# A change to a kernel

A Trainium2 kernel in raw Bass. Each change is traced through the code before it is run; then its result is given, and at the end why.

## The inputs

From the reference program:

~~~python
D_MODEL = 1024
BATCH = 1
SEQ = 512
DEPTH = 2
N_MIXERS = 3
D_FF = 2816
LN_EPS = 1e-5
ALPHA = (2 * DEPTH) ** 0.25
BETA = (8 * DEPTH) ** -0.25
GRID_W = 64
NA_HEADS = 16
NA_HEAD_DIM = D_MODEL // NA_HEADS
NA_ROWS = 8
NA_COLS = 16
NA_QB = 16
HGRN_HEAD_DIM = 128
HGRN_HEADS = D_MODEL // HGRN_HEAD_DIM
HGRN_CHUNK = 64
S5_GROUP_CH = 16
S5_STATE = 64
S5_GROUPS = D_MODEL // S5_GROUP_CH
S5_GROUP_BLOCK = 16
N_NA_LAYERS = (DEPTH + N_MIXERS - 1) // N_MIXERS
N_HGRN_LAYERS = (DEPTH + N_MIXERS - 2) // N_MIXERS
N_S5_LAYERS = (DEPTH + N_MIXERS - 3) // N_MIXERS
kernel_name = 'hybrid_na_hgrn2_s5_macaron_deepnorm_encoder'
_drawn_inputs = setup_inputs
def setup_inputs(seed: int = 0) -> dict:
    key = jax.random.key(seed)
    ks = jax.random.split(key, 24)
    d = D_MODEL
    def nrm(k, shape, s):
        return jax.random.normal(k, shape, jnp.float32) * s
    s5_shape = (N_S5_LAYERS, 2, S5_GROUPS, S5_STATE)
    n_idx = jnp.arange(S5_STATE, dtype=jnp.float32)
    return {
        'x': nrm(ks[0], (BATCH, SEQ, d), 1.0),
        'c': nrm(ks[1], (BATCH, d), 1.0),
        'ada_w': nrm(ks[2], (DEPTH, d, 9 * d), d ** -0.5),
        'ada_b': nrm(ks[3], (DEPTH, 9 * d), 0.01),
        'ln_g': 1.0 + nrm(ks[4], (DEPTH, 3, d), 0.01),
        'ln_b': nrm(ks[5], (DEPTH, 3, d), 0.01),
        'ffn_w_in': nrm(ks[6], (DEPTH, 2, d, 2 * D_FF), d ** -0.5),
        'ffn_w_out': nrm(ks[7], (DEPTH, 2, D_FF, d), BETA * D_FF ** -0.5),
        'na_w_qkv': nrm(ks[8], (N_NA_LAYERS, d, 3 * d), d ** -0.5),
        'na_rpb': nrm(ks[9], (N_NA_LAYERS, NA_HEADS, 2 * NA_ROWS - 1, 2 * NA_COLS - 1), 0.1),
        'na_w_out': nrm(ks[10], (N_NA_LAYERS, d, d), BETA * d ** -0.5),
        'hgrn_w_in': nrm(ks[11], (N_HGRN_LAYERS, d, 5 * d), d ** -0.5),
        'hgrn_lb_logits': nrm(ks[12], (2, DEPTH, d), 0.1),
        'hgrn_norm_g': 1.0 + nrm(ks[13], (N_HGRN_LAYERS, d), 0.01),
        'hgrn_w_out': nrm(ks[14], (N_HGRN_LAYERS, d, d), BETA * d ** -0.5),
        's5_a_re': -0.5 + nrm(ks[15], s5_shape, 0.01),
        's5_a_im': math.pi * n_idx + nrm(ks[16], s5_shape, 0.01),
        's5_log_dt': jax.random.uniform(ks[17], (N_S5_LAYERS, 2, S5_GROUPS), jnp.float32, math.log(1e-3), math.log(1e-1)),
        's5_b_re': nrm(ks[18], (N_S5_LAYERS, S5_GROUPS, S5_STATE, S5_GROUP_CH), (2 * S5_GROUP_CH) ** -0.5),
        's5_b_im': nrm(ks[19], (N_S5_LAYERS, S5_GROUPS, S5_STATE, S5_GROUP_CH), (2 * S5_GROUP_CH) ** -0.5),
        's5_c_re': nrm(ks[20], (N_S5_LAYERS, S5_GROUPS, S5_GROUP_CH, S5_STATE), S5_STATE ** -0.5),
        's5_c_im': nrm(ks[21], (N_S5_LAYERS, S5_GROUPS, S5_GROUP_CH, S5_STATE), S5_STATE ** -0.5),
        's5_d': nrm(ks[22], (N_S5_LAYERS, d), 1.0),
        's5_w_out': nrm(ks[23], (N_S5_LAYERS, d, 2 * d), BETA * d ** -0.5),
    }
def setup_inputs(seed=0):
    import zlib
    import numpy as np
    out = dict(_drawn_inputs(seed))
    spreads = {}
    factors = {'ada_b': 7.337, 'na_rpb': 8.0, 'hgrn_lb_logits': 8.0, 'hgrn_norm_g': 8.0}
    for name, (base, spread) in spreads.items():
        noise = np.random.default_rng([zlib.crc32(name.encode()), seed]).standard_normal(out[name].shape)
        drawn = base * np.exp(spread * noise) if base else spread * noise
        out[name] = jnp.asarray(drawn.astype(out[name].dtype))
    for name, factor in factors.items():
        out[name] = (out[name] * factor).astype(out[name].dtype)
    return out
~~~

## The kernel

This version passes the check below. Parts that the changes do not touch are left out, as marked.

~~~python
from contextlib import ExitStack
import concourse.bass as bass
from concourse import mybir
class Phase:
    def __init__(self, kind, iters, body, kt, ffn=None, layer=None, sub=None, half=None, tile0=0, mixer=None, last=False,
                 per_tile=1, ln=None):
        self.kind, self.iters, self.body, self.kt = kind, iters, body, kt
        self.ffn, self.layer, self.sub, self.half, self.tile0 = ffn, layer, sub, half, tile0
        self.mixer, self.last, self.per_tile, self.ln = mixer, last, per_tile, ln
        self.ada = None
class AdaRide:
    def __init__(self, n, ride0, layer, half0, start=0):
        self.n, self.ride0, self.layer, self.half0, self.start = n, ride0, layer, half0, start
P = 128
# ... lines 15 to 22 left out
T = 512
D = 1024
KT = D // P
F = 2816
FT = F // P
LAYERS = 2
# ... lines 29 to 38 left out
KEYS = ROWS * KW
# ... lines 40 to 47 left out
HG_BANK = [0, 1, 2, 0, 1]
MIX_OUT_BANK = [[0, 1, 2, 4], [5, 0, 1, 2]]
CH = 64
NCH = T // CH
HALF_PAIRS = [12, 10]
NLN = 6
PIPELINED = ("na", "hg")
DVE_CENTRED = 4
FIN_ACT = [2, 5, 7]
FIN_DVE = [0, 1, 3, 4, 6]
FIN_LAST = 7
FIN_BANK = [0, 1, 2, 3, 5, 6, 7, 4]
# ... lines 60 to 65 stand in the diff
BOOT_K0 = [0, 4, 6, 8]
BOOT_DVE = [8, 7, 7]
BOOT_BASE = [0, 7, 13]
BOOT_Q = 3
BOOT_STEPS = 19
X_BANK = [4, 5, 3]
class Semaphores:
    def __init__(self, sem):
        self.w_hi_done = sem("w_hi_done")
        self.w_lo_done = sem("w_lo_done")
        self.unit_done = sem("unit_done")
        self.pair_free = sem("pair_free")
        self.silu_done = sem("silu_done")
        self.g32_done = sem("g32_done")
# ... lines 80 to 85 stand in the diff
        self.zeroed = sem("zeroed")
        self.stat_done = sem("stat_done")
        self.mean_taken = sem("mean_taken")
        self.mean_spread = sem("mean_spread")
        self.mean_copied = sem("mean_copied")
        self.tok_done = sem("tok_done")
        self.var_done = sem("var_done")
        self.sd_done = sem("sd_done")
        self.rstd_spread = sem("rstd_spread")
        self.rstd_done = sem("rstd_done")
        self.cent_done = sem("cent_done")
        self.pool_cent_done = sem("pool_cent_done")
        self.norm_done = sem("norm_done")
        self.h_hi_done = sem("h_hi_done")
# ... lines 100 to 191 left out
def plan_phases():
    phases = []
    def add(**k):
# ... lines 195 to 215 left out
    for n, ph in enumerate(phases):
        ph.n = n
        ph.u0, ph.p0, ph.y0, ph.t0 = unit, pair, otile, stat
        ph.uses, ph.last_user = list(uses), list(last_user)
# ... lines 220 to 231 left out
def build(nc, x_in, c_in, ada_w, ada_b, ln_g, ln_b, ffn_w_in, ffn_w_out, na_w_qkv, na_rpb, na_w_out,
# ... lines 233 to 235 left out
    with ctx:
        def sb(name, shape, dt=F32, where=ctx):
            return where.enter_context(nc.sbuf_tensor(name, shape, dt))
        sb("lead", [P, 96])
        x = sb("x", [P, KT, T])
        h_hi = sb("h_hi", [P, KT, T], F32R)
        h_lo = sb("h_lo", [P, KT, T], F32R)
        raw = [sb(f"raw{s}", [P, KT, P]) for s in range(4)]
        w_hi = [sb(f"w_hi{s}", [P, KT, P], F32R) for s in range(4)]
        w_lo = [sb(f"w_lo{s}", [P, KT, P], F32R) for s in range(4)]
        zt = [sb(f"zt{i}", [P, T]) for i in range(2)]
        sq = sb("sq", [P, T])
# ... lines 248 to 250 left out
        tok = sb("tok", [P, 4, T // P])
        h32 = [sb(f"h32_{i}", [P, T]) for i in range(2)]
        ident = sb("ident", [P, P])
# ... lines 254 to 262 left out
        A = sb("A", [P, NLN, KT])
        B = sb("B", [P, NLN, KT])
# ... lines 265 to 290 left out
        with reg:
# ... lines 292 to 298 left out
            bias = [sb(f"bias{i}", [P, 3, KEYS], where=reg) for i in range(2)]
# ... lines 300 to 346 left out
        ps = ctx.enter_context(nc.psum_tensor("ps", [P, 8, 512], F32))
        flat = ps[:].rearrange("p b n -> p (b n)")
        S = Semaphores(lambda name: ctx.enter_context(nc.semaphore(name)))
# ... lines 350 to 380 left out
        def drive(eng, convert, finish, end, after, ride=None, tail=None, gather=None):
            for n, ph in enumerate(phases):
# ... lines 383 to 395 left out
                first = 1
                if ph.kind in PIPELINED:
                    steps(1)
                    steps(2)
                    first = 3
                if ph.ada is not None and ph.ada.start == 1:
                    steps(1)
                    first = 2
# ... lines 404 to 431 left out
        def _(sp):
            def load(ph, i, s):
                slot_free(sp, S.w_lo_done, ph, i, s)
                if ph.kind == "hg" and s == 4 and isinstance(i, int):
                    sp.wait_ge(S.unit_done, ph.u0)
# ... lines 437 to 453 left out
            def boot_load(q, row):
                k0, k1 = BOOT_K0[q], BOOT_K0[q + 1]
                src = ada[0, row, :, 0:2 * D].rearrange("p (m c) -> p m c", m=2)[:, :, k0 * P:k1 * P]
# ... lines 457 to 465 left out
                sp.dma_start(dst.rearrange("p (m c) -> p m c", m=2), src).then_inc(S.boot_loaded[b], 16)
# ... lines 467 to 494 left out
            for n, ph in enumerate(phases):
                if ph.kind == "na":
                    sp.wait_ge(S.tab_in, 16)
                    sp.wait_ge(S.unit_done, ph.u0)
                    tab_loads(0)
                if ph is phases[-1]:
                    sp.wait_ge(S.g_ready, phases[n - 1].p0 + 2 * phases[n - 1].iters)
                with sp.Fori(1, ph.iters) as i:
                    for s in range(ph.body):
                        load(ph, i, s)
                        if ph.ada is not None:
# ... lines 506 to 509 left out
                for s in range(4):
                    if nxt is not None and s < nxt.body:
                        load(nxt, 0, s)
                    if nxt is not None and nxt.ada is not None and nxt.ada.start == 0:
                        ada_loads(nxt, 0, s)
                if nxt is not None and nxt.body == 5:
                    load(nxt, 0, 4)
            for h in range(2):
                for dst, src in ((last_gain(h), ln_g), (last_shift(h), ln_b)):
                    row = src[LAYERS - 1, 2:3, h * HM:(h + 1) * HM]
                    sp.dma_start(dst, row.to_broadcast([P, HM])).then_inc(S.fin_in, 16)
# ... lines 521 to 525 left out
        def _(act):
            def convert(ph, i, s):
                act.wait_ge(S.w_loaded[s], lot(ph, i, s))
                slot_free(act, S.unit_done, ph, i, s)
                nc.scalar.activation(w_hi[s][:, 0:ph.kt, :], raw[s][:, 0:ph.kt, :], ACT.Copy).then_inc(S.w_hi_done, 1)
            def finish(ph, i, s):
                if ph.kind == "in" and s % 2 == 1:
                    pair = ph.p0 + s // 2 + i * 2
                    act.wait_ge(S.unit_done, unit_of(ph, i, s) + 1)
                    act.wait_ge(S.pair_free, pair + 1)
                    nc.scalar.activation(s_tmp[s // 2][:], ps[:, s - 1, :], ACT.Silu).then_inc(S.silu_done, 1)
# ... lines 537 to 545 stand in the diff
                    if s == 0:
                        act.wait_ge(S.unit_done, unit_of(ph, i, s) + 1)
                        if not (isinstance(i, int) and i == 0):
                            act.wait_ge(S.s_mm, i * 2)
                        nc.scalar.activation(q_sb[:, ::-1, ::-1].rearrange("p c r -> p r c"), ps[:, 0, :].rearrange("p (r c) -> p r c", r=ROWS),
                                             ACT.Copy, scale=HD ** -0.5).then_inc(S.q_ready, 1)
                        if not (isinstance(i, int) and i == 0):
                            keys_turned(i - 1)
# ... lines 554 to 568 left out
            def hgrn_step(ph, i, s):
                later = not (isinstance(i, int) and i == 0)
                bank = ps[:, HG_BANK[s], :]
                if s in (0, 1):
# ... lines 573 to 575 left out
                    nc.scalar.activation(f_sig[s][:], bank, ACT.Sigmoid).then_inc(S.ev_done, 1)
# ... lines 577 to 580 left out
                if s == 2:
# ... lines 582 to 585 left out
                    nc.scalar.activation(v_raw[:], bank, ACT.Copy).then_inc(S.ev_done, 1)
                    for d in range(2):
# ... lines 588 to 592 left out
                        nc.scalar.activation(lg[d][:], lg[d][:], ACT.Exp, scale=-1.0).then_inc(S.e2_done, 1)
                if s == 3:
# ... lines 595 to 599 left out
                    nc.scalar.activation(q_sig[:], bank, ACT.Sigmoid).then_inc(S.ev_done, 1)
# ... lines 601 to 604 left out
                if s == 4:
# ... lines 606 to 609 left out
                    nc.scalar.activation(gt_sig[:], bank, ACT.Sigmoid).then_inc(S.ev_done, 1)
# ... lines 611 to 631 left out
            def root(j, heads_gated):
# ... lines 633 to 636 left out
                nc.scalar.activation(hstat[:, 1], hstat[:, 0], ACT.Ln, bias=eps_col[:], scale=1.0 / P).then_inc(S.lnv_done, 1)
                act.wait_ge(S.lnv_done, j + 1)
                nc.scalar.activation(hstat[:, 1], hstat[:, 1], ACT.Exp, scale=-0.5).then_inc(S.hrstd_done, 1)
            def exponent(j, hp):
                act.wait_ge(S.neg_done, j * 2 + hp + 1)
                for cb in range(CB):
                    ins = nc.scalar.activation(p_sb[hp][:, cb], p_sb[hp][:, cb], ACT.Exp,
                                               bias=p_neg[hp][:, cb:cb + 1], accum_out=p_sum[hp][:, cb:cb + 1])
# ... lines 645 to 662 left out
            def make_h(n):
                def high(k):
                    act.wait_ge(S.norm_done, n * KT + k + 1)
                    nc.scalar.activation(h_hi[:, k, :], x[:, k, :], ACT.Identity, bias=B[:, n, k:k + 1],
                                         scale=A[:, n, k:k + 1]).then_inc(S.h_hi_done, 1)
                def whole(k):
                    if n * KT + k >= 2:
# ... lines 670 to 676 stand in the diff
                high(2)
                for k in range(3, KT):
                    high(k)
                    whole(k - 1)
                whole(KT - 1)
            def after(ph, nxt):
                if ph.kind != "out" or not ph.last:
                    return
                n = ph.ln
                if nxt is not None and nxt.body > 3:
                    convert(nxt, 0, 3)
                act.wait_ge(S.var_done, n + 1)
                nc.scalar.activation(tok[:, 2], tok[:, 2], ACT.Sqrt).then_inc(S.sd_done, 1)
                if n < NLN - 1:
                    act.wait_ge(S.mean_spread, n + 1)
                    act.wait_ge(S.cent_done, DVE_CENTRED * n + 1)
                    nc.scalar.activation(mean[:], ps[:, 6, :], ACT.Copy).then_inc(S.mean_copied, 1)
                    make_h(n + 1)
                else:
                    act.wait_ge(S.shift_done, 1)
                    for h in FIN_ACT:
                        act.wait_ge(S.fin_mm, FIN_TURNED[h])
                        nc.scalar.activation(out_half(h), ps[:, FIN_BANK[h], :], ACT.Identity, bias=tok[:, 1, h // 2:h // 2 + 1],
                                             scale=tok[:, 3, h // 2:h // 2 + 1]).then_inc(S.fin_scaled, 1)
            def x_across(k):
                act.wait_ge(S.xt_mm, k + 1)
                nc.scalar.activation(x[:, k, :], ps[:, X_BANK[k % 3], :], ACT.Copy, scale=ALPHA).then_inc(S.xt_done, 1)
            def boot_h(q):
                ks = range(BOOT_K0[q], BOOT_K0[q + 1])
                act.wait_ge(S.xt_done, ks[-1] + 1)
                for k in ks:
                    act.wait_ge(S.norm_done, k + 1)
                    nc.scalar.activation(h_hi[:, k, :], x[:, k, :], ACT.Identity, bias=B[:, 0, k:k + 1],
                                         scale=A[:, 0, k:k + 1]).then_inc(S.h_hi_done, 1)
                for k in ks:
                    if k >= 2:
                        act.wait_ge(S.h_ready, k - 1)
                    nc.scalar.activation(h32[k % 2][:], x[:, k, :], ACT.Identity, bias=B[:, 0, k:k + 1],
                                         scale=A[:, 0, k:k + 1]).then_inc(S.h32_done, 1)
# ... lines 716 to 733 left out
        def _(dve):
# ... lines 735 to 739 left out
            def convert(ph, i, s):
                dve.wait_ge(S.w_hi_done, unit_of(ph, i, s) + 1)
                nc.vector.tensor_tensor(w_lo[s][:, 0:ph.kt, :], raw[s][:, 0:ph.kt, :], w_hi[s][:, 0:ph.kt, :].bitcast(F32),
                                        ALU.subtract).then_inc(S.w_lo_done, 1)
            def finish(ph, i, s):
                if ph.kind == "in" and s % 2 == 1:
# ... lines 746 to 748 left out
                    nc.vector.tensor_tensor(g32[par][:], s_tmp[par][:], ps[:, s, :], ALU.mult).then_inc(S.pair_free, 1)
                    dve.wait_ge(S.pair_free, pair + 3)
                    nc.vector.tensor_scalar(g_hi[:, bass.ds(i * 2 + par, 1)], g32[par][:], 1.0, None, ALU.mult).then_inc(S.g_hi_done, 1)
                    dve.wait_ge(S.g_hi_done, pair + 1)
                    nc.vector.tensor_tensor(g_lo[:, bass.ds(i * 2 + par, 1)], g32[par][:],
                                            g_hi[:, bass.ds(i * 2 + par, 1)].bitcast(F32), ALU.subtract).then_inc(S.g_ready, 1)
                if ph.kind == "out" and s % ph.per_tile == ph.per_tile - 1:
# ... lines 756 to 758 left out
                    m = M[:, ph.ln, :]
                    bank = MIX_OUT_BANK[i][s] if ph.mixer is not None else 4 + j % 2
                    xo = x[:, bass.ds(tile, 1)]
                    if not ph.last:
                        if ph.ln > 0:
                            dve.wait_ge(S.x_ready, KT * ph.ln)
                        nc.vector.scalar_tensor_tensor(out=xo, in0=ps[:, bank, :], scalar=m[:, bass.ds(tile, 1)], in1=xo,
                                                       op0=ALU.mult, op1=ALU.add).then_inc(S.y_read, 1)
                    else:
                        if ph.ffn is None:
# ... lines 769 to 776 stand in the diff
                        elif 1 <= tile < KT - 1:
                            add_square(ph, tile - 1)
                if ph.kind == "na":
                    later = not (isinstance(i, int) and i == 0)
                    if s == 0 and later:
                        attend_0(i - 1)
                    if s == 1:
                        dve.wait_ge(S.unit_done, unit_of(ph, i, s) + 1)
# ... lines 785 to 794 left out
            def add_square(ph, tile):
                dve.wait_ge(S.zeroed, 2 * (ph.ln + 1))
                dve.wait_ge(S.qsum_done, tile + ph.t0 + 2)
                dve.wait_ge(S.sq_done, tile + ph.ln * KT + 1)
                nc.vector.tensor_tensor(qsum[:], qsum[:], sq[:], ALU.add).then_inc(S.qsum_done, 1)
# ... lines 800 to 809 left out
            def add_bias(j, hp):
# ... lines 811 to 823 left out
                nc.vector.tensor_scalar(p_neg[hp][:], p_max[hp][:], -1.0, None, ALU.mult).then_inc(S.neg_done, 1)
# ... lines 825 to 832 left out
            def attended(j):
# ... lines 834 to 837 left out
                nc.vector.tensor_scalar(ona_hi[:, bass.ds(j, 1)], zt[0][:], 1.0, None, ALU.mult).then_inc(S.o_hi_done, 1)
# ... lines 839 to 948 left out
            def normed(j):
                dve.wait_ge(S.hrstd_done, j + 1)
                blocks = lambda a: a.rearrange("p (b c) -> p b c", c=P)
# ... lines 952 to 954 left out
            def gated(j):
# ... lines 956 to 960 left out
                nc.vector.tensor_scalar(ohg_hi[:, bass.ds(j, 1)], on[:], 1.0, None, ALU.mult).then_inc(S.hhi_done, 1)
# ... lines 962 to 964 left out
            def ada_steps(slot, steps, k, w, row, last, arrived, free, width=HM):
                dve.wait_ge(*arrived)
                if k == 0:
                    if not (isinstance(slot, int) and slot == 0):
                        dve.wait_ge(S.acc_out_ready, slot)
                    nc.vector.tensor_scalar(acc[:, 0:width], w, c_silu[:, row:row + 1], None, ALU.mult).then_inc(S.ada_step, 1)
                    return
                dve.wait_ge(S.ada_step, steps + k)
                if k < last:
                    nc.vector.scalar_tensor_tensor(out=acc[:, 0:width], in0=w, scalar=c_silu[:, row:row + 1], in1=acc[:, 0:width],
                                                   op0=ALU.mult, op1=ALU.add).then_inc(S.ada_step, 1)
                    return
                if free is not None:
                    dve.wait_ge(*free)
                nc.vector.scalar_tensor_tensor(out=acc_out[:, 0:width], in0=w, scalar=c_silu[:, row:row + 1], in1=acc[:, 0:width],
                                               op0=ALU.mult, op1=ALU.add).then_inc(S.acc_out_ready, 1)
            def ride_ada(ph, i, s):
                ride = i + ph.ada.ride0
                free = (S.ada_reduced, BOOT_Q) if isinstance(ride, int) and ride == 0 else (S.squares_turned, ride)
# ... lines 984 to 994 left out
            def sum_ride(ph, i):
# ... lines 996 to 1003 left out
                nc.vector.tensor_reduce(ride_sums[:].rearrange("p i c m -> p i (c m)")[:, bass.ds(i - ph.ada.start, 1)],
                                        squares[:].rearrange("p (i n s) -> p i n s", i=1, s=SQ), AX.X, ALU.add).then_inc(S.ride_summed, 1)
            def take_mods(ph):
# ... lines 1007 to 1010 left out
                nc.vector.tensor_tensor(mods[:, layer].rearrange("p a b -> p (a b)")[:, c0:c1], ps[:, ROW_BANK, 0:n * HT],
                                        vec[:, layer, c0:c1], ALU.add).then_inc(S.mods_taken, 1)
                dve.wait_ge(S.mods_taken, ph.ada.n + 1)
            def boot_columns(q):
# ... lines 1015 to 1019 left out
                nc.vector.tensor_copy(B[:, 0, c], mods[:, 0, 0, c]).then_inc(S.norm_done, BOOT_K0[q + 1] - BOOT_K0[q])
            def columns(n, layer, sub):
# ... lines 1022 to 1026 left out
                col(nc.vector.tensor_scalar(t, sc, 1.0, None, ALU.add))
                col(nc.vector.tensor_tensor(A[:, n], g, t, ALU.mult))
                col(nc.vector.tensor_tensor(t, b, t, ALU.mult))
                col(nc.vector.tensor_tensor(B[:, n], t, sh, ALU.add))
            def scale(n, layer, sub):
                col(nc.vector.tensor_scalar(M[:, n], mods[:, layer, 3 * sub + 2], 1.0 if sub == 1 else 0.5, None, ALU.mult))
            def low_parts(n, k):
                dve.wait_ge(S.h32_done, n * KT + k + 1)
                nc.vector.tensor_tensor(h_lo[:, k, :], h32[k % 2][:], h_hi[:, k, :].bitcast(F32), ALU.subtract).then_inc(S.h_ready, 1)
            def after(ph, nxt):
                if ph.ada is not None:
                    take_mods(ph)
                    if ph.n == 0:
                        scale(0, 0, 0)
                    if ph.n == 2:
                        columns(1, 0, 1)
                        scale(1, 0, 1)
                        columns(2, 0, 2)
                        scale(2, 0, 2)
                    if ph.n == 7:
                        columns(3, 1, 0)
                        scale(3, 1, 0)
                    if ph.n == 8:
                        columns(4, 1, 1)
                        scale(4, 1, 1)
                    if ph.n == 11:
                        columns(5, 1, 2)
                        scale(5, 1, 2)
                if ph.kind != "out" or not ph.last:
                    return
                n = ph.ln
                def centre(k):
                    nc.vector.tensor_tensor(x[:, k, :], x[:, k, :], ps[:, 6, :], ALU.subtract).then_inc(S.cent_done, 1)
                def normalise(k):
                    if k < DVE_CENTRED:
                        dve.wait_ge(S.cent_done, DVE_CENTRED * n + k + 1)
                    else:
                        dve.wait_ge(S.pool_cent_done, (KT - DVE_CENTRED) * n + k - DVE_CENTRED + 1)
                    nc.vector.tensor_tensor(x[:, k, :], x[:, k, :], ps[:, 7, :], ALU.mult).then_inc(S.norm_done, 1)
                blocks = T // P
                dve.wait_ge(S.stat_done, 2 * n + 1)
                nc.vector.tensor_copy(tok[:, 0], ps[:, 6, 0:blocks]).then_inc(S.mean_taken, 1)
                dve.wait_ge(S.mean_taken, n + 1)
                nc.vector.tensor_tensor(tok[:, 1], tok[:, 0], tok[:, 0], ALU.mult).then_inc(S.tok_done, 1)
                dve.wait_ge(S.tok_done, 2 * n + 1)
                dve.wait_ge(S.stat_done, 2 * n + 2)
                nc.vector.scalar_tensor_tensor(out=tok[:, 2], in0=ps[:, 7, 0:blocks], scalar=EPS, in1=tok[:, 1],
                                               op0=ALU.add, op1=ALU.subtract).then_inc(S.tok_done, 1)
                dve.wait_ge(S.tok_done, 2 * n + 2)
                nc.vector.tensor_scalar(tok[:, 2], tok[:, 2], EPS, None, ALU.max).then_inc(S.var_done, 1)
                dve.wait_ge(S.sd_done, n + 1)
                nc.vector.reciprocal(tok[:, 3], tok[:, 2]).then_inc(S.rstd_done, 1)
                if n == NLN - 1:
                    finished()
                    return
# ... lines 1082 to 1089 stand in the diff
                    normalise(k)
                if nxt is not None and nxt.body > 3:
                    convert(nxt, 0, 3)
                for k in range(DVE_CENTRED, KT):
                    normalise(k)
                    low_parts(n + 1, k - DVE_CENTRED)
                for k in range(KT - DVE_CENTRED, KT - 2):
# ... lines 1097 to 1099 left out
            def finished():
                dve.wait_ge(S.rstd_done, NLN)
                nc.vector.scalar_tensor_tensor(out=tok[:, 1], in0=tok[:, 0], scalar=-1.0, in1=tok[:, 3],
                                               op0=ALU.mult, op1=ALU.mult).then_inc(S.shift_done, 1)
                dve.wait_ge(S.fin_in, 16 * 4)
                for m, h in enumerate(FIN_DVE):
                    dve.wait_ge(S.fin_mm, FIN_TURNED[h])
                    nc.vector.scalar_tensor_tensor(out=out_half(h), in0=ps[:, FIN_BANK[h], :], scalar=tok[:, 0, h // 2:h // 2 + 1],
                                                   in1=last_gain(h), op0=ALU.subtract, op1=ALU.mult).then_inc(S.fin_centred, 1)
                    dve.wait_ge(S.fin_centred, m + 1)
                    nc.vector.scalar_tensor_tensor(out=out_half(h), in0=out_half(h), scalar=tok[:, 3, h // 2:h // 2 + 1],
                                                   in1=last_shift(h), op0=ALU.mult, op1=ALU.add).then_inc(S.fin_ready[h], 1)
                h = FIN_LAST
                dve.wait_ge(S.fin_ready[h], 1)
                nc.vector.tensor_tensor(out_half(h), out_half(h), last_shift(h), ALU.add).then_inc(S.fin_ready[h], 1)
            nc.vector.memset(one[:], 1.0).then_inc(S.const_done, 1)
            nc.vector.memset(eps_col[:], EPS).then_inc(S.const_done, 1)
            nc.vector.memset(mean_w[:], 1.0 / D).then_inc(S.pair_free, 2)
            nc.vector.memset(hstat[:], 0.0).then_inc(S.y_read, 2)
            dve.wait_ge(S.const_done, 3)
            nc.vector.tensor_reduce(pick[:], ident[:].rearrange("p (q r) -> p r q", r=SQ), AX.X, ALU.add).then_inc(S.pick_done, 1)
# ... lines 1121 to 1170 left out
        def _(pool):
            nc.gpsimd.memset(ident[:], 0.0).then_inc(S.hconst, 1)
# ... lines 1173 to 1176 left out
            def restart_sums(n):
                if n > 0:
                    pool.wait_ge(S.stat_done, 2 * n)
# ... lines 1180 to 1231 left out
            def hgrn_constants():
# ... lines 1233 to 1236 left out
                for d in range(2):
                    first = (CH - 1) * d
                    nc.gpsimd.memset(keep[d][:].rearrange("p (c t) -> p c t", t=CH)[:, :, first:first + 1], 0.0).then_inc(S.hconst, 1)
                done = 5
                for d in range(2):
                    nc.gpsimd.memset(tri_f[:], 1.0).then_inc(S.hconst, 1)
                    done += 1
                    pool.wait_ge(S.hconst, done)
# ... lines 1245 to 1247 left out
                    pool.wait_ge(S.hconst, done)
# ... lines 1249 to 1255 left out
                    pool.wait_ge(S.hconst, done)
                    nc.gpsimd.tensor_copy(tri[d][:], tri_f[:]).then_inc(S.hconst, 1)
                    done += 1
                    pool.wait_ge(S.hconst, done)
                nc.gpsimd.memset(tri_f[:, 0:1], 0.0).then_inc(S.am_zero, 1)
            def both_ways(j):
# ... lines 1262 to 1264 left out
                nc.gpsimd.tensor_tensor(am_both[:], am[0][:], am[1][:], ALU.add).then_inc(S.am_summed, 1)
            def gates(i):
# ... lines 1267 to 1270 left out
                nc.gpsimd.tensor_tensor(q_raw[:], q_raw[:], q_sig[:], ALU.mult).then_inc(S.qs_done, 1)
# ... lines 1272 to 1274 left out
                nc.gpsimd.tensor_tensor(gt[:], gt_raw[:], gt_sig[:], ALU.mult).then_inc(S.gs_done, 1)
                for d in range(2):
# ... lines 1277 to 1283 left out
                    nc.gpsimd.tensor_tensor(part(qg[d][:]), part(e1[d][:]),
                                            gam[d][:, lo:lo + NCH - 1].rearrange("p (a b) -> p a b", b=1).to_broadcast([P, NCH - 1, CH]),
                                            ALU.mult).then_inc(S.qg_done, 1)
            first = True
            for ph in phases:
                if ph.kind == "na":
                    pool.wait_ge(S.unit_done, ph.u0)
# ... lines 1291 to 1294 left out
                if ph.kind == "hg":
                    pool.wait_ge(S.unit_done, ph.u0)
# ... lines 1297 to 1302 left out
                if ph.kind == "out" and ph.last:
                    if first:
                        restart_sums(0)
                        nc.gpsimd.memset(sq[:], 0.0).then_inc(S.qsum_done, 2)
                        nc.gpsimd.memset(zsum[:], 0.0).then_inc(S.zsum_done, 2)
                        pool.wait_ge(S.zsum_done, 2)
                        first = False
                    else:
                        restart_sums(ph.ln)
# ... lines 1312 to 1317 left out
                    if ph.ln < NLN - 1:
                        centre(ph)
                        next_residual(ph.ln)
# ... lines 1321 to 1323 left out
        def _(pe):
            def unit(ph, i, s, bank, hi, lo, first, start, stop, ready=None, at0=0, between=None):
                pe.wait_ge(S.w_lo_done, unit_of(ph, i, s) + 1)
                for k in range(ph.kt):
                    if ready is not None:
                        pe.wait_ge(ready[0], ready[1] + k + 1)
                    if between is not None and k == ph.kt - (2 if ph.mixer is None else 1):
                        between(ph)
                    a, b = hi[:, at0 + k, :], lo[:, at0 + k, :]
                    nc.tensor.matmul(ps[:, bank, :], w_hi[s][:, k, :], a, start=start and k == 0, stop=False)
                    nc.tensor.matmul(ps[:, bank, :], w_hi[s][:, k, :], b, start=False, stop=False)
# ... lines 1335 to 1341 stand in the diff
                        if k == joins:
                            pe.wait_ge(S.w_lo_done, ph.u0 + s + 1)
                            if free is not None and s % 2 == 0:
                                pe.wait_ge(S.pair_free, free + s // 2 + 1)
                        for at in range(0 if k == joins else k, k + 1 if k >= joins else 0):
                            nc.tensor.matmul(ps[:, bank, :], w_hi[s][:, at, :], h_hi[:, at, :], start=at == 0, stop=False)
                            nc.tensor.matmul(ps[:, bank, :], w_lo[s][:, at, :], h_hi[:, at, :], start=False, stop=False)
                for s, bank in enumerate(banks):
                    for k in range(KT):
                        if s == 0:
                            pe.wait_ge(S.h_ready, n * KT + k + 1)
                        ins = nc.tensor.matmul(ps[:, bank, :], w_hi[s][:, k, :], h_lo[:, k, :], start=False, stop=k == KT - 1)
                    ins.then_inc(S.unit_done, 1)
            def out_part(ph, s, ks, bank_free=None):
                hi, lo, ready = (ona_hi, ona_lo, S.o_ready) if ph.mixer == "na" else (ohg_hi, ohg_lo, S.ho_ready)
                bank = MIX_OUT_BANK[0][s]
                if ks[0] == 0:
                    pe.wait_ge(S.w_lo_done, ph.u0 + s + 1)
                    pe.wait_ge(*bank_free)
                for k in ks:
                    pe.wait_ge(ready, k + 1)
                    nc.tensor.matmul(ps[:, bank, :], w_hi[s][:, k, :], hi[:, k, :], start=k == 0, stop=False)
                    nc.tensor.matmul(ps[:, bank, :], w_hi[s][:, k, :], lo[:, k, :], start=False, stop=False)
# ... lines 1365 to 1377 stand in the diff
            def sums_of_seven(ph):
                if ph.ln == NLN - 1:
                    pe.wait_ge(S.zsum_done, ph.t0 + KT + 1)
                    token_sums(6, zsum, True)
                pe.wait_ge(S.qsum_done, ph.t0 + KT + 1)
                token_sums(7, qsum, True)
            def keep_busy(ph, times):
# ... lines 1385 to 1403 stand in the diff
                    kt = (h % 2) * HT + k
                    ins = nc.tensor.transpose(ps[:, FIN_BANK[h], k * P:(k + 1) * P], x[:, kt, (h // 2) * P:(h // 2 + 1) * P], ident[:])
                if ks[-1] == HT - 1:
                    ins.then_inc(S.fin_mm, 1)
            def last_statistics(ph):
                n = ph.ln
# ... lines 1410 to 1419 stand in the diff
                pe.wait_ge(S.mean_taken, n + 1)
                turned(5, range(HT))
                pe.wait_ge(S.var_done, n + 1)
                turned(6, range(HT))
                turned(7, range(HT))
            def reduce_boot(q):
                k0, n = BOOT_K0[q], BOOT_K0[q + 1] - BOOT_K0[q]
                column = lambda k: (k // n) * KT + k0 + k % n
                if q > 0:
                    b = (q - 1) * 4 + 3
                    pe.wait_ge(S.boot_loaded[b], 48)
                    pe.wait_ge(S.norm_done, k0)
# ... lines 1432 to 1439 left out
            def x_turned(h):
                pe.wait_ge(S.x_loaded[h], 16)
                for k in range(h * HT, (h + 1) * HT):
                    if k >= 3:
                        pe.wait_ge(S.xt_done, k - 2)
                    for t in range(T // P):
                        ins = nc.tensor.transpose(ps[:, X_BANK[k % 3], t * P:(t + 1) * P], x_tok[:, t, k * P:(k + 1) * P], ident[:])
                    ins.then_inc(S.xt_mm, 1)
            def boot_high(s, ks):
                pe.wait_ge(S.w_lo_done, s + 1)
                for k in ks:
                    pe.wait_ge(S.h_hi_done, k + 1)
                    nc.tensor.matmul(ps[:, s, :], w_hi[s][:, k, :], h_hi[:, k, :], start=k == 0, stop=False)
                    nc.tensor.matmul(ps[:, s, :], w_lo[s][:, k, :], h_hi[:, k, :], start=False, stop=False)
            def boot_low(s, ks):
                for k in ks:
                    pe.wait_ge(S.h_ready, k + 1)
                    ins = nc.tensor.matmul(ps[:, s, :], w_hi[s][:, k, :], h_lo[:, k, :], start=False, stop=k == KT - 1)
# ... lines 1458 to 1475 left out
            def keys(j):
# ... lines 1477 to 1479 left out
                for w in range(CB * 2):
                    src = v_win[:, w // 2].rearrange("p a b -> p (a b)")[:, (w % 2) * P:(w % 2 + 1) * P]
# ... lines 1482 to 1540 left out
            def hgrn(j, part):
                first = isinstance(j, int) and j == 0
                if part in (0, 1):
# ... lines 1544 to 1547 left out
                    bank = product_bank(j, d)
# ... lines 1549 to 1556 left out
                    for ch in range(NCH):
                        row, col = CH * (ch % 2), CH * ch
# ... lines 1559 to 1780 left out
~~~

## The check

Each version is built for the chip and then run in the instruction-level simulator with its race detector on. The run must end, and the outputs must be finite and agree with the reference within bounds. A version can fail by a data race, a semaphore race, a deadlock, NaN or inf, wrong values, a read of memory that it has not written, or a refusal by the build. The simulator fills memory that was never written with NaN and refuses most reads of bytes that still belong to an earlier tile.

## Change 1, to the kernel above

~~~diff
--- before.py
+++ after.py
@@ -60,6 +60,7 @@
 FIN_TURNED = [1, 3, 2, 4, 5, 6, 7, 8]
 HM = D // 2
 HT = HM // P
+TH = T // 2
 ROW_BANK = 6
 MAX_RIDES = 6
 SQ = 32
@@ -80,6 +81,10 @@
         self.g_hi_done = sem("g_hi_done")
         self.g_ready = sem("g_ready")
         self.y_read = sem("y_read")
+        self.y_half = sem("y_half")
+        self.sq_half = sem("sq_half")
+        self.norm_half = sem("norm_half")
+        self.h_half = sem("h_half")
         self.zsum_done = sem("zsum_done")
         self.sq_done = sem("sq_done")
         self.qsum_done = sem("qsum_done")
@@ -537,9 +542,16 @@
                 if ph.kind == "out" and ph.last and s % ph.per_tile == ph.per_tile - 1:
                     j = s // ph.per_tile
                     tile = i * (ph.body // ph.per_tile) + j
-                    act.wait_ge(S.y_read, tile + ph.y0 + 3)
-                    act.wait_ge(S.qsum_done, tile + ph.t0 + 2)
-                    nc.scalar.activation(sq[:], x[:, bass.ds(tile, 1)], ACT.Square).then_inc(S.sq_done, 1)
+                    if isinstance(tile, int) and tile == KT - 1:
+                        act.wait_ge(S.y_half, ph.ln + 1)
+                        act.wait_ge(S.qsum_done, tile + ph.t0 + 2)
+                        nc.scalar.activation(sq[:, 0:TH], x[:, tile, 0:TH], ACT.Square).then_inc(S.sq_half, 1)
+                        act.wait_ge(S.y_read, tile + ph.y0 + 3)
+                        nc.scalar.activation(sq[:, TH:T], x[:, tile, TH:T], ACT.Square).then_inc(S.sq_done, 1)
+                    else:
+                        act.wait_ge(S.y_read, tile + ph.y0 + 3)
+                        act.wait_ge(S.qsum_done, tile + ph.t0 + 2)
+                        nc.scalar.activation(sq[:], x[:, bass.ds(tile, 1)], ACT.Square).then_inc(S.sq_done, 1)
                 if ph.kind == "out" and ph.last and s == 2 and isinstance(i, int) and i == ph.iters - 1:
                     nc.scalar.activation(warm[:], one[:], ACT.Sqrt)
                 if ph.kind == "na":
@@ -670,7 +682,10 @@
                         act.wait_ge(S.h_ready, n * KT + k - 1)
                     nc.scalar.activation(h32[k % 2][:], x[:, k, :], ACT.Identity, bias=B[:, n, k:k + 1],
                                          scale=A[:, n, k:k + 1]).then_inc(S.h32_done, 1)
-                high(0)
+                for t0, t1, ready, made in ((0, TH, (S.norm_half, n), S.h_half), (TH, T, (S.norm_done, n * KT + 1), S.h_hi_done)):
+                    act.wait_ge(*ready)
+                    nc.scalar.activation(h_hi[:, 0, t0:t1], x[:, 0, t0:t1], ACT.Identity, bias=B[:, n, 0:1],
+                                         scale=A[:, n, 0:1]).then_inc(made, 1)
                 whole(0)
                 high(1)
                 whole(1)
@@ -769,8 +784,13 @@
                             dve.wait_ge(S.x_ready, KT * ph.ln)
                         else:
                             dve.wait_ge(S.y_read, ph.y0 + 2)
-                        nc.vector.scalar_tensor_tensor(out=xo, in0=ps[:, bank, :], scalar=m[:, bass.ds(tile, 1)],
-                                                       in1=xo, op0=ALU.mult, op1=ALU.add).then_inc(S.y_read, 1)
+                        if isinstance(tile, int) and tile == KT - 1:
+                            for t0, t1, done in ((0, TH, S.y_half), (TH, T, S.y_read)):
+                                nc.vector.scalar_tensor_tensor(out=x[:, tile, t0:t1], in0=ps[:, bank, t0:t1], scalar=m[:, tile:tile + 1],
+                                                               in1=x[:, tile, t0:t1], op0=ALU.mult, op1=ALU.add).then_inc(done, 1)
+                        else:
+                            nc.vector.scalar_tensor_tensor(out=xo, in0=ps[:, bank, :], scalar=m[:, bass.ds(tile, 1)],
+                                                           in1=xo, op0=ALU.mult, op1=ALU.add).then_inc(S.y_read, 1)
                         if ph.mixer is None:
                             if not (isinstance(i, int) and tile == KT - 1):
                                 add_square(ph, tile)
@@ -1082,8 +1102,11 @@
                 dve.wait_ge(S.y_read, ph.y0 + KT + 2)
                 dve.wait_ge(S.mean_spread, n + 1)
                 centre(0)
-                dve.wait_ge(S.rstd_spread, n + 1)
-                normalise(0)
+                dve.wait_ge(S.cent_done, DVE_CENTRED * n + 1)
+                dve.wait_ge(S.rstd_spread, 2 * n + 1)
+                nc.vector.tensor_tensor(x[:, 0, 0:TH], x[:, 0, 0:TH], ps[:, 7, 0:TH], ALU.mult).then_inc(S.norm_half, 1)
+                dve.wait_ge(S.rstd_spread, 2 * n + 2)
+                nc.vector.tensor_tensor(x[:, 0, TH:T], x[:, 0, TH:T], ps[:, 7, TH:T], ALU.mult).then_inc(S.norm_done, 1)
                 dve.wait_ge(S.mean_copied, n + 1)
                 for k in range(1, DVE_CENTRED):
                     centre(k)
@@ -1335,7 +1358,18 @@
                     ins = nc.tensor.matmul(ps[:, bank, :], w_lo[s][:, k, :], a, start=False, stop=stop and k == ph.kt - 1)
                 ins.then_inc(S.unit_done, 1)
             def first_units(ph, banks, n, free=None):
-                for k in range(KT):
+                pe.wait_ge(S.h_half, n)
+                for t0, t1 in ((0, TH), (TH, T)):
+                    if t0 > 0:
+                        pe.wait_ge(S.h_hi_done, n * KT + 1)
+                    for s, bank in enumerate(banks[:3]):
+                        if t0 == 0:
+                            pe.wait_ge(S.w_lo_done, ph.u0 + s + 1)
+                            if free is not None and s % 2 == 0:
+                                pe.wait_ge(S.pair_free, free + s // 2 + 1)
+                        nc.tensor.matmul(ps[:, bank, t0:t1], w_hi[s][:, 0, :], h_hi[:, 0, t0:t1], start=True, stop=False)
+                        nc.tensor.matmul(ps[:, bank, t0:t1], w_lo[s][:, 0, :], h_hi[:, 0, t0:t1], start=False, stop=False)
+                for k in range(1, KT):
                     pe.wait_ge(S.h_hi_done, n * KT + k + 1)
                     for s, bank in enumerate(banks):
                         joins = 3 if s == 3 else 0
@@ -1365,13 +1399,13 @@
                     ins = nc.tensor.matmul(ps[:, bank, :], w_lo[s][:, k, :], hi[:, k, :], start=False, stop=k == KT - 1)
                 if ks[-1] == KT - 1:
                     ins.then_inc(S.unit_done, 1)
-            def token_sums(bank, src, first):
-                for b in range(T // P):
+            def token_sums(bank, src, first, blocks=range(T // P)):
+                for b in blocks:
                     ins = nc.tensor.matmul(ps[:, bank, b:b + 1], src[:, b * P:(b + 1) * P], mean_w[:, 0:1], start=first and b == 0,
                                            stop=not first and b == T // P - 1, skip_group_check=True)
                 return ins
-            def spread(bank, row):
-                for b in range(T // P):
+            def spread(bank, row, blocks=range(T // P)):
+                for b in blocks:
                     ins = nc.tensor.matmul(ps[:, bank, b * P:(b + 1) * P], tok[:, row, b:b + 1].to_broadcast([P, P]), ident[:],
                                            start=True, stop=True)
                 return ins
@@ -1385,19 +1419,26 @@
                 moving = ona_hi if ph.mixer == "na" else ohg_hi if ph.mixer == "hg" else g_hi
                 for _ in range(times):
                     nc.tensor.matmul(ps[:, 3, :], w_hi[0][:, 0, :], moving[:, 0, :], start=True, stop=True)
+            def last_sums(ph):
+                pe.wait_ge(S.y_half, ph.ln + 1)
+                token_sums(6, x[:, KT - 1, :], False, (0, 1))
+                pe.wait_ge(S.y_read, ph.y0 + KT + 2)
+                token_sums(6, x[:, KT - 1, :], False, (2, 3)).then_inc(S.stat_done, 1)
+                pe.wait_ge(S.sq_half, ph.ln + 1)
+                token_sums(7, sq, False, (0, 1))
+                pe.wait_ge(S.sq_done, (ph.ln + 1) * KT)
+                token_sums(7, sq, False, (2, 3)).then_inc(S.stat_done, 1)
             def statistics(ph):
                 n = ph.ln
                 pe.wait_ge(S.zsum_done, ph.t0 + KT + 1)
                 token_sums(6, zsum, True)
-                pe.wait_ge(S.y_read, ph.y0 + KT + 2)
-                token_sums(6, x[:, KT - 1, :], False).then_inc(S.stat_done, 1)
-                pe.wait_ge(S.sq_done, (n + 1) * KT)
-                token_sums(7, sq, False).then_inc(S.stat_done, 1)
+                last_sums(ph)
                 pe.wait_ge(S.mean_taken, n + 1)
                 spread(6, 0).then_inc(S.mean_spread, 1)
                 keep_busy(ph, 1)
                 pe.wait_ge(S.rstd_done, n + 1)
-                spread(7, 3).then_inc(S.rstd_spread, 1)
+                spread(7, 3, (0, 1)).then_inc(S.rstd_spread, 1)
+                spread(7, 3, (2, 3)).then_inc(S.rstd_spread, 1)
                 keep_busy(ph, 9)
             def turned(h, ks):
                 for k in ks:
@@ -1410,10 +1451,7 @@
                 pe.wait_ge(S.y_read, ph.y0 + KT + 1)
                 turned(0, range(HT))
                 turned(2, range(HT))
-                pe.wait_ge(S.y_read, ph.y0 + KT + 2)
-                token_sums(6, x[:, KT - 1, :], False).then_inc(S.stat_done, 1)
-                pe.wait_ge(S.sq_done, (n + 1) * KT)
-                token_sums(7, sq, False).then_inc(S.stat_done, 1)
+                last_sums(ph)
                 turned(1, range(HT))
                 turned(3, range(HT))
                 turned(4, range(HT))
~~~

### Trace

1. The hunks, in order.
- `TH = T // 2` = 256, a new constant.
- Four new semaphores: `y_half`, `sq_half`, `norm_half`, `h_half`.
- ScalarE `finish`: for the last tile (7), the square into `sq` is split at column 256. The first half increments `sq_half`, the second `sq_done`.
- ScalarE `make_h`: `high(0)` becomes two halves of `h_hi[:, 0]`, with `h_half` and then `h_hi_done`.
- VectorE `finish`: the last residual update of `x[:, 7]` is split, with `y_half` and then `y_read`. It reads an output bank in two halves.
- VectorE `after`: `normalise(0)` is replaced by two halves reading `ps[:, 7]`, waiting on `rstd_spread` at 2n+1 and 2n+2.
- TensorE `first_units`: k = 0 is issued in column halves for `banks[:3]`, and the loop starts at k = 1.
- `token_sums` and `spread` gain `blocks`.
- `last_sums` is new. `statistics` uses it and spreads bank 7 in two signalled parts.
- `last_statistics` uses `last_sums`.

2. Residual split. For tile = 7, VectorE writes `x[:, 7, 0:256]` and increments `y_half`, then writes `x[:, 7, 256:512]` and increments `y_read`. There is one `y_half` per norm, so after norm n it holds n+1, which matches `act.wait_ge(S.y_half, ph.ln + 1)`. `y_read` still gains one for the tile. Does either half overlap the other? No: the columns are disjoint, and both read a bank whose sums were complete before the first half. The operands are one PSUM tensor and one SBUF tensor, which VectorE may take. The lines computing `tile` in VectorE's `finish` are left out; the existing test `isinstance(i, int) and tile == KT - 1` shows that the last tile is met with a plain integer.

3. Square split. The first half waits on `y_half` n+1 and on `qsum_done` at tile + t0 + 2, so the earlier reading of `sq` by `add_square` is finished before either half is written. The second half follows on the same engine after waiting for `y_read` at y0 + 10. The increments are one `sq_half` and one `sq_done`, so `sq_done` still reaches 8(n+1). `last_sums` reads blocks 0 and 1 (columns 0:256) after `sq_half`, and blocks 2 and 3 after `sq_done`. Each reader waits for its own writer.

4. `last_sums` flags. `token_sums(6, x[:, 7], False, (0, 1))` has `start=False` and `stop=False`. The (2, 3) call stops at b = 3. The sole start is in `token_sums(6, zsum, True)` at b = 0, so nothing clears bank 6's bits between the two parts. Does VectorE read bank 6 too early? It waits for `stat_done` 2n+1, which rides on the last matmul into bank 6, after which the PE works in bank 7. Bank 7 follows the same pattern with `stat_done` 2n+2. `stat_done` still gains two per norm, for both `statistics` and `last_statistics`.

5. The spread of the reciprocal deviation. TensorE now runs
`spread(7, 3, (0, 1)).then_inc(S.rstd_spread, 1)`
`spread(7, 3, (2, 3)).then_inc(S.rstd_spread, 1)`
with no wait between them. VectorE runs `dve.wait_ge(S.rstd_spread, 2 * n + 1)` and then multiplies by `ps[:, 7, 0:TH]`. Trace n = 0: the first pair of matmuls completes and the semaphore becomes 1. VectorE, with `cent_done` at 1, is released and streams columns 0:256 of bank 7 over all 128 partitions. At that moment TensorE is issuing matmuls into columns 256:384 and 384:512 of the same bank 7, over the same partitions.
Are the two ordered by any line? TensorE's next wait comes after `keep_busy`, and nothing waits for `norm_half` before the second spread. VectorE's wait for 2n+2 comes only after its first read. So the write and the read are unordered.

6. Do disjoint columns excuse it? One bank is 2 KiB, 512 fp32 columns, so both halves lie in bank 7. The Trainium skill's page "PSUM — Partial Sum Buffer" says that two engines on one bank and 32-partition quadrant at once raise `PSUM_COLLISION`, disjoint columns included, and that colliding reads mostly return wrong data. The surrounding code already keeps to this: ScalarE's copy of bank 6 waits for `cent_done`, and VectorE waits for `mean_copied` before `centre(1)` reads bank 6 again, although both are reads. The new pair has no such wait. It is a PSUM bank conflict at norms 0 to 4; norm 5 returns earlier through `finished()`.

7. Normalise and `make_h` counts. `norm_half` becomes n+1 after norm n. `make_h(n + 1)` waits for that same number under its own n, so 1 for the first call. `norm_done` still gains one for k = 0, reaching 8·1 + 1 = 9 at n = 1, which is what the second half waits for. `h_half` is 1 when `first_units` with n = 1 waits for 1. `h_hi` halves are disjoint, so TensorE reading columns 0:256 while ScalarE writes 256:512 is harmless. `whole(0)` follows the second half on ScalarE, after its `norm_done` wait.

8. `first_units`. For bank s in the first three:
- t0 = 0: `w_hi` with `start=True` into columns 0:256, then `w_lo` adds.
- t0 = 256: `w_hi` with `start=True` into columns 256:512, then `w_lo` adds.
- k = 1: `w_hi` with `start=at == 0`, that is False, over all 512 columns.

Does the second start leave the first half alone? The same PSUM page states that a `first_mm` matmul clears the bits of the whole 2 KiB bank on the quadrants written, whichever columns it writes. So after t0 = 256 the bits of columns 0:256 are clear. At k = 1 those columns are overwritten and their k = 0 product is lost, while 256:512 add correctly. Tokens 0 to 255 lose one eighth of the contraction for three units. That is a second, deterministic fault: finite wrong values. These matmuls lack `skip_group_check`; what the group check would say is not printed, so no verdict rests on it.

9. The fourth bank and removed waits. With `joins = 3` for s = 3, the catch-up runs at = 0..3 with its start at 0, so it is whole. For s < 3, `k == joins` would need k = 0, which no longer occurs; the `w_lo_done` and `pair_free` waits were moved into the new t0 == 0 block. These close.

10. Weighing. Two faults stand. The bank 7 overlap is met first, at norm 0, before `first_units` for n = 1 runs, and nothing in the code orders the two accesses, so a race detector should report it on any schedule. The lost k = 0 partial sums would follow as wrong values. No wait forms a cycle, and no unwritten bytes are read. The forecast is a data race on PSUM bank 7, with wrong values the likeliest alternative.

Verdict before the run: it fails with a data race (chance of passing: 3 in 100).

### Result

The version failed with a data race.

~~~text
PsumBankConflict: PSUM bank conflict (core 0): DVE READ(ps) and the earlier PE WRITE(ps) both use PSUM bank 7, partitions 0-31, and nothing orders them: the earlier instruction is PE instruction #1702 and engine DVE is only synchronized with PE instructions through #1700.
Prior Instruction I-8271 :  PE Matmult out=[dt.float32@ps_set+3968:[[4096, 128], [1, 128]]] in=[dt.float32@ident_set:[[128, 128], [1, 128]], dt.float32@tok_set+15:[[16, 128], [0, 128]]] start_tensor_calc=True stop_tensor_calc=True tile_size=(128, 128) tile_position=(0, 0)  update:S[rstd_spread]++1
Current Instruction I-4229 : DVE TensorTensor wait:S[rstd_spread]>=1 out=[dt.float32@x_set:[[4096, 128], [1, 256]]] in=[dt.float32@x_set:[[4096, 128], [1, 256]], dt.float32@ps_set+3584:[[4096, 128], [1, 256]]] op=AluOpType.mult  update:S[norm_half]++1
~~~

## Trying a fix

Steps 5 and 6 found this: PE #1702, the spread ending at `ps_set+3968`, is unordered with DVE's read at `ps_set+3584`, bank 7. The second spread must wait for `norm_half`. Step 8's second start also needs removing: one start per bank suffices.

~~~diff
--- before.py
+++ after.py
@@ -1368,5 +1368,5 @@
                             if free is not None and s % 2 == 0:
                                 pe.wait_ge(S.pair_free, free + s // 2 + 1)
-                        nc.tensor.matmul(ps[:, bank, t0:t1], w_hi[s][:, 0, :], h_hi[:, 0, t0:t1], start=True, stop=False)
+                        nc.tensor.matmul(ps[:, bank, t0:t1], w_hi[s][:, 0, :], h_hi[:, 0, t0:t1], start=t0 == 0, stop=False)
                         nc.tensor.matmul(ps[:, bank, t0:t1], w_lo[s][:, 0, :], h_hi[:, 0, t0:t1], start=False, stop=False)
                 for k in range(1, KT):
@@ -1439,4 +1439,5 @@
                 pe.wait_ge(S.rstd_done, n + 1)
                 spread(7, 3, (0, 1)).then_inc(S.rstd_spread, 1)
+                pe.wait_ge(S.norm_half, n + 1)
                 spread(7, 3, (2, 3)).then_inc(S.rstd_spread, 1)
                 keep_busy(ph, 9)
~~~

The wait places the second spread after the first read, and `rstd_spread` at 2n+2 places the second read after that spread. VectorE needs only the first spread for `norm_half`, so no cycle forms. One start clears the whole bank's bits; columns 256:512 are then overwritten once and added to afterwards. The main risk is the group check, which may refuse an unstarted column range; `token_sums` skips that check for a similar pattern. Chance of passing: 62 in 100.

The patched version passed the check.

The run confirms that the wait orders the bank 7 accesses and that the group check accepts `start=t0 == 0`. The patch cures the fault, but gives up overlapping the second spread with the first multiply. "The second spread must wait for `norm_half`" is too strong: placing one half in another free bank would also separate them. The start hunk was not tested alone, and the patched version was not run on a chip.

## Why change 1 failed

The rule goes by bank and quadrant, not by column, as the Trainium skill's page "PSUM — Partial Sum Buffer" states. The kernel before change 1 signalled once, after all four blocks of bank 7, so VectorE's first multiply from bank 7 came after every write of that spread.

A chip would be exposed too (not run): that page measures a TensorE write beside a VectorE read in one bank as `PSUM_COLLISION`, readers mostly getting wrong data, when they overlap in time.

The trace in hindsight. Step 5 decided it, with step 6 supplying the bank rule. The result settles the question in step 6, whether disjoint columns excuse the overlap: they do not.

The second fault, in step 8, was not reached by the failing run. By the PSUM page, the second `start=True` clears the bits of columns 0:256, so the first k = 1 matmul overwrites the two k = 0 `h_hi` products. The k = 0 `h_lo` product is added later and survives, so step 8's "one eighth of the contraction" is slightly too much. The patched version does not have this fault: `start=t0 == 0` leaves one clear per bank. The wrong values themselves were never run.

Step 2's claim that the output bank's sums were complete rested on waits in left-out lines.

To carry over. When one PSUM result is split so that a reader starts after the first part, check that the parts still being written by TensorE lie in another bank or another 32-partition quadrant, or that one of the two accesses waits for the other; disjoint columns of one bank and quadrant do not help. When a `start=True` matmul is split by columns, count the starts per bank and quadrant.
